# State-space layer with gated output, then forget-gate attention with gated output

A Trainium2 kernel in Tile, and a series of changes to it. Each change is traced through the code, then its result is given.

The kernel runs two modulated layers on 1024 tokens of width 1024, kept feature-major in eight strips of 128 partitions. Projections split each operand into a high and a low `F32R` part and accumulate three products in PSUM tiles. The first layer sends its strips through the DRAM tiles `u_d`, `z_d` and `y_d`; the second writes `v_d`, `k_d`, `q_d` and `f_d`, then takes each head's scores, softmax and values in chunks of 256 queries. Modulation columns in `mod` come from one `gemv` per column on the Vector engine, with the weight rows loaded on the `Q` queue. Pool slots and tracked reads and writes of tiles give the waits between engines, while `tc.issue_after` only fixes the order within one queue.

## The inputs

The reference program's inputs, by name, type and shape:

~~~text
x: float32 [1, 1024, 1024]
c: float32 [1, 1024]
a_norm_g: float32 [1, 1024]
a_mod_w: float32 [1, 1024, 3072]
a_mod_b: float32 [1, 3072]
a_w_in: float32 [1, 1024, 2048]
a_log_dt: float32 [1, 64]
a_A_re: float32 [1, 64, 64]
a_A_im: float32 [1, 64, 64]
a_B_re: float32 [1, 64, 64, 16]
a_B_im: float32 [1, 64, 64, 16]
a_C_re: float32 [1, 64, 16, 64]
a_C_im: float32 [1, 64, 16, 64]
a_D: float32 [1, 1024]
a_w_glu: float32 [1, 1024, 1024]
a_b_glu: float32 [1, 1024]
a_w_out: float32 [1, 1024, 1024]
kv_norm_g: float32 [1024]
kv_mod_w: float32 [1024, 2048]
kv_mod_b: float32 [2048]
kv_w: float32 [1024, 2064]
kv_f_bias: float32 [16]
k_norm_g: float32 [64]
b_norm_g: float32 [1, 1024]
b_mod_w: float32 [1, 1024, 3072]
b_mod_b: float32 [1, 3072]
b_w_in: float32 [1, 1024, 2048]
q_norm_g: float32 [1, 64]
b_w_out: float32 [1, 1024, 1024]
~~~

## The kernel

This version passes the check below. Parts that the changes do not touch are left out, as marked.

~~~python
import itertools
import math
from contextlib import ExitStack
import numpy as np
import concourse.bass as bass
import concourse.tile as tile
from concourse import mybir
from concourse.bass_utils import run_bass_kernel_spmd
from concourse.masks import make_identity
F32 = mybir.dt.float32
F32R = mybir.dt.float32r
BF16 = mybir.dt.bfloat16
AF = mybir.ActivationFunctionType
ALU = mybir.AluOpType
PSUM = bass.MemoryType.PSUM
DRAM = bass.MemoryType.DRAM
P = 128
D = 1024
KT = D // P
L = 1024
NG = 64
GC = 16
NS = 64
TC = 8
NCH = L // TC
NH = 16
HD = 64
HL = L // 2
EPS = 1e-6
BIG = 1e30
MAGIC = 12582912.0
LOOK = 2
U_FIRST = 4
F_ROWS, Z_END = 2, 2
Z_FIRST, Z_STEP = 8, 2
ORDER = ((0, 0), (0, 1), (0, 2), (0, 3), (1, 0), (1, 1), (1, 2), (1, 3))
OUT_SEQ = ((0, 0), (1, 0), (0, 1), (1, 1), (2, 0), (2, 1), (3, 0), (3, 1),
           (4, 0), (5, 0), (6, 0), (7, 0), (6, 1), (7, 1), (4, 1), (5, 1))
PI_LO = 3.1415925
def trunk(tc, a, out):
    nc = tc.nc
    V, S, G, T, Q = nc.vector, nc.scalar, nc.gpsimd, nc.tensor, nc.sync
    top = ExitStack()
    with top:
        cst = top.enter_context(tc.tile_pool(name="cst", bufs=1))
        wpool = top.enter_context(tc.tile_pool(name="wpool", bufs=2))
        apool = top.enter_context(tc.tile_pool(name="apool", bufs=1))
        dram = top.enter_context(tc.tile_pool(name="dram", bufs=1, space=DRAM))
        pj = top.enter_context(tc.tile_pool(name="pj", bufs=2, space=PSUM))
        modx = ExitStack()
        modp = modx.enter_context(tc.tile_pool(name="modp", bufs=2, side="right"))
        def ctile(shape, nm, dt=F32):
            return cst.tile(shape, dt, name=nm, tag=nm)
# ... lines 54 to 62 left out
        c_b = modp.tile([P, D], F32, name="c_b", tag="c_b", bufs=1)
# ... lines 64 to 70 left out
        def weight_strip(src, shape, l_eng=None, pool=None):
            raw = (pool or wpool).tile(shape, F32, name="w_raw", tag="w_raw", bufs=2 if pool else 1)
            Q.dma_start(out=raw, in_=src)
            hi = wpool.tile(shape, F32R, name="w_hi", tag="w_hi")
            lo = wpool.tile(shape, F32R, name="w_lo", tag="w_lo")
            split(raw, hi, lo, None, l_eng)
            return hi, lo
        def copy_on(eng, o, i):
            if eng is S:
                S.activation(o, i, AF.Copy)
            elif eng is G:
                G.tensor_scalar(out=o, in0=i, scalar1=1.0, scalar2=0.0, op0=ALU.mult, op1=ALU.add)
            else:
                V.tensor_copy(out=o, in_=i)
        def split(x, hi, lo, h_eng=None, l_eng=None):
            copy_on(h_eng or S, hi, x)
            (l_eng or V).tensor_tensor(out=lo, in0=x, in1=hi.bitcast(F32), op=ALU.subtract)
        def act_tiles(more=0):
            return [[[apool.tile([P, HL + more * i], F32R, name=f"a{p}{k}_{i}", tag=f"a{p}{k}_{i}") for i in range(2)]
                     for k in range(KT)] for p in "HL"]
        def project_part(ps, w, act, half, ks, k0=0, k1=KT - 1):
            for k in ks:
                for n, (wt, at) in enumerate(((0, 0), (0, 1), (1, 0))):
                    T.matmul(ps, w[wt][:, k, :], act[at][k][half], start=(k == k0 and n == 0), stop=(k == k1 and n == 2))
        def project(w, act, half, nm):
            ps = pj.tile([P, HL], F32, name="pj_" + nm, tag="pj")
            project_part(ps, w, act, half, range(KT))
            return ps
        def project_late(w, act, nm):
            ps = [pj.tile([P, HL], F32, name=f"pj_{nm}{i}", tag="pj") for i in range(2)]
            for ks in (range(KT - 1), range(KT - 1, KT)):
                for i in range(2):
                    project_part(ps[i], w, act, i, ks)
            return ps
        S.activation(c_b, c_b, AF.Silu)
        mod = ctile([P, 64], "mod")
        def gemv(mw, n):
            V.tensor_tensor_reduce(out=mw, in0=mw, in1=c_b, scale=1.0, scalar=0.0,
                                   op0=ALU.mult, op1=ALU.add, accum_out=mod[:, n:n + 1])
        mod_next, mod_held = [2 * KT], []
        def mod_load(behind):
            n = mod_next[0]
            if n < 64:
                mw = mwp.tile([P, D], F32, name="modw", tag="modw")
                with tc.issue_after(behind):
                    Q.dma_start(out=mw, in_=a["modw"][n])
                mod_held.append((n, mw))
                mod_next[0] += 1
        def mod_take(behind, keep=0):
            while len(mod_held) > keep:
                n, mw = mod_held.pop(0)
                with tc.issue_after(behind):
                    gemv(mw, n)
        def mod_bias(lo, hi, nm):
            t = ctile([P, hi - lo], nm)
            V.tensor_tensor(out=t, in0=mod[:, lo:hi], in1=vec["modb"][:, lo:hi], op=ALU.add)
            return t
        def mod_scale(lo, hi, g, nm):
            t = mod_bias(lo, hi, nm)
            V.scalar_tensor_tensor(out=t, in0=t, scalar=1.0, in1=g, op0=ALU.add, op1=ALU.mult)
            V.tensor_scalar(out=t, in0=t, scalar1=-0.5, scalar2=None, op0=ALU.mult)
            return t
        def neg2_rsqrt(v, r, ps, o):
            S.activation(v, ps, AF.Identity, bias=eps_t)
            S.activation(r, v, AF.Ln)
            S.activation(r, r, AF.Exp, scale=-0.5)
            V.tensor_tensor(out=v, in0=v, in1=r, op=ALU.mult)
            V.tensor_tensor(out=v, in0=v, in1=r, op=ALU.mult)
            V.scalar_tensor_tensor(out=o, in0=v, scalar=-3.0, in1=r, op0=ALU.add, op1=ALU.mult)
        def modulated(x, k, i, s, sh, act, pool=None, l_eng=None):
            sl = slice(HL * i, HL * i + HL)
            h = pool.tile([P, HL], F32, name="hmod", tag="hmod", bufs=2) if pool else x[k][:, sl]
            S.activation(act[0][k][i], x[k][:, sl], AF.Identity, scale=s[:, k:k + 1], bias=sh[:, k:k + 1])
            V.tensor_scalar(out=h, in0=x[k][:, sl], scalar1=s[:, k:k + 1], scalar2=sh[:, k:k + 1], op0=ALU.mult, op1=ALU.add)
            (l_eng or V).tensor_tensor(out=act[1][k][i], in0=h, in1=act[0][k][i].bitcast(F32), op=ALU.subtract)
        z_d = dram.tile([D, 2, HL], F32, name="z_d", tag="z_d")
        u_d = dram.tile([D, TC, NCH], F32, name="u_d", tag="u_d")
        y_d = dram.tile([KT, P, 8 * NCH], F32, name="y_d", tag="y_d")
        def y_rows(e):
            return y_d[e].rearrange("(i c) (g k) -> (c g) i k", c=GC, k=NCH)
        l0 = ExitStack()
        with l0:
            s5 = l0.enter_context(tc.tile_pool(name="s5", bufs=1, reuse_waits="tile"))
            x0x = ExitStack()
            xp = x0x.enter_context(tc.tile_pool(name="xp", bufs=1, reuse_waits="tile"))
            pj0 = x0x.enter_context(tc.tile_pool(name="pj0", bufs=1, space=PSUM, reuse_waits="tile"))
            tmp = x0x.enter_context(tc.tile_pool(name="s5tmp", bufs=1, reuse_waits="tile"))
            are = tmp.tile([P, NG], F32, name="are")
            aim = tmp.tile([P, NG], F32, name="aim")
            ldt = tmp.tile([NG, 1], F32, name="ldt")
# ... lines 161 to 164 left out
            def tt(o, x, y, op, eng=V):
                return eng.tensor_tensor(out=o, in0=x, in1=y, op=op).ins
            def mul(o, x, y, eng=V):
                return tt(o, x, y, ALU.mult, eng)
            def halves(nm, top_v, bot_v):
                t = (tmp if nm[0] == "s" else s5).tile([P, 1], F32, name=nm, tag=nm)
                G.memset(t[0:64], top_v)
                G.memset(t[64:128], bot_v)
                return t
# ... lines 174 to 179 left out
            ebase = tmp.tile([P, NG], F32, name="ebase")
            G.memset(ebase, e32)
            def exp_exact(o, y, t, base):
                G.tensor_tensor(out=o, in0=base, in1=y, op=ALU.pow)
                V.tensor_scalar(out=t, in0=y, scalar1=ecorr, scalar2=1.0, op0=ALU.mult, op1=ALU.add)
                mul(o, o, t)
            dt1 = tmp.tile([NG, 1], F32, name="dt1")
            dt1t = tmp.tile([NG, 1], F32, name="dt1t")
            exp_exact(dt1, ldt, dt1t, ebase[0:NG, 0:1])
            ddt = tmp.tile([NG, NG], F32, name="ddt")
            V.tensor_scalar(out=ddt, in0=ident[0:NG, 0:NG], scalar1=dt1, scalar2=None, op0=ALU.mult)
            onest = tmp.tile([NG, P], F32, name="onest")
            G.memset(onest, 1.0)
            dps = pj0.tile([P, NG], F32, name="dps", tag="dps")
            T.matmul(dps[:, 0:NG], onest, ddt, start=True, stop=True)
            dt = tmp.tile([P, NG], F32, name="dt")
            V.tensor_copy(out=dt, in_=dps[:, 0:NG])
            t0 = tmp.tile([P, NG], F32, name="t0")
            mag = tmp.tile([P, NG], F32, name="mag")
            adt = tmp.tile([P, NG], F32, name="adt")
            adt1 = tmp.tile([P, NG], F32, name="adt1")
            mul(adt, are, dt)
            exp_exact(mag, adt, adt1, ebase)
            q2 = q2x = modp.tile([P, L], F32, name="q2x", tag="q2x", bufs=1)
# ... lines 204 to 209 left out
            u01 = [[pj0.tile([P, HL], F32, name=f"u{e}_{c}", tag=f"u{e}_{c}") for c in range(2)] for e in range(2)]
            def mod_tile(n):
                mw = xp.tile([P, D], F32, name="mwx", tag="xw", bufs=7)
                d = Q.dma_start(out=mw, in_=a["modw"][n])
                gemv(mw, n)
                return d
            CH = ((0, 0, 512), (1, 0, 256), (1, 256, 514))
            TOK = (0, 512, 768)
            def in_part(ps, w, c, ks):
                i, c0, c1 = CH[c]
                for k in ks:
                    for n, (wt, at) in enumerate(((0, 0), (0, 1), (1, 0))):
                        m = T.matmul(ps[:, 0:c1 - c0], w[wt][:, k, :], act[at][k][i][:, c0:c1],
                                     start=(k == 0 and n == 0), stop=(k == KT - 1 and n == 2)).ins
                return m
            wu = pj.tile([P, HL], F32, name="wu", tag="pj")
            for _ in range(18):
                T.matmul(wu[:, 0:P], onesm, onesm, start=True, stop=True)
            mps = [pj.tile([P, HL], F32, name=f"msx{i}", tag="pj") for i in range(2)]
            for k in range(KT):
                mod_tile(8 + k)
                xt = xp.tile([P, L], F32, name="xt", tag="xw", bufs=7)
# ... lines 232 to 241 left out
                sq = xp.tile([P, L], F32, name="sqx", tag="sqx", bufs=2)
# ... lines 243 to 249 left out
            raw2 = wpool.tile([P, KT, P], F32, name="w_raw", tag="w_raw", bufs=1)
            Q.dma_start(out=raw2, in_=a["a_w_in"][2])
            w2 = [xp.tile([P, KT, P], F32R, name=f"w2{i}", tag=f"w2{i}") for i in range(2)]
            split(raw2, *w2)
            for k in range(KT):
                last_mod = mod_tile(k)
                hi, b = act[0][k][1][:, HL:], vec["modb"][:, k:k + 1]
                m = mod[:, k:k + 1].broadcast_to([P, 2])
                S.activation(hi, m, AF.Identity, bias=b)
                last_lo = V.scalar_tensor_tensor(out=act[1][k][1][:, HL:], in0=m, scalar=b, in1=hi.bitcast(F32),
                                                 op0=ALU.add, op1=ALU.subtract).ins
            with tc.issue_after(sq_end):
                S.preload_act_table_set("natural_log_exp_and_others")
            vx = xp.tile([P, L], F32, name="vx")
            for i in range(2):
                sl = slice(HL * i, HL * i + HL)
                neg2_rsqrt(vx[:, sl], q2[:, sl], mps[i], q2[:, sl])
            def chunk(w, c, nm):
                ps = pj.tile([P, HL], F32, name=f"{nm}_{c}", tag="pj")
                return ps, in_part(ps, w, c, range(KT))
            def width(c):
                return 512 if c == 0 else 256
            def u_norm(ps, c, pool=None):
                et = (pool or s5).tile([P, HL], F32, name="et", tag="et", bufs=2 if pool else 3)
                n = width(c)
                V.tensor_tensor(out=et[:, 0:n], in0=ps[:, 0:n], in1=q2[:, TOK[c]:TOK[c] + n], op=ALU.mult)
                return et
            def u_strip(e, w=None, done=(), ets=()):
                w = w or weight_strip(a["a_w_in"][e], [P, KT, P])
                ut = s5.tile([P, TC, NCH], F32, name="ut", tag="ut")
                bi = s5.tile([P, 1], F32, name="bi", tag="bi", bufs=3)
                for c in (2, 0, 1):
                    et, m = None, None
                    if c < 2 and ets:
                        et = ets[c]
                    else:
                        ps, m = (done[c], None) if c < 2 and done else chunk(w, c, f"u{e}")
                        if c == 2:
                            V.tensor_copy(out=bi, in_=ps[:, 256:257])
                        et = u_norm(ps, c)
                    n, k0 = width(c), TOK[c] // TC
                    S.activation(ut[:, :, k0:k0 + n // TC].rearrange("p j k -> p k j"),
                                 et[:, 0:n].rearrange("p (k j) -> p k j", j=TC), AF.Identity, bias=bi)
                    if c == 1:
                        Q.dma_start(out=u_d[P * e:P * e + P], in_=ut)
                    yield m
            def z_strip(e):
                w = weight_strip(a["a_w_in"][8 + e], [P, KT, P], l_eng=V)
                ez = [s5.tile([P, TC, 64], F32, name=f"ez{i}", tag="et", bufs=3) for i in range(2)]
# ... lines 299 to 316 left out
            th = tmp.tile([P, 8, NG], F32, name="th")
# ... lines 318 to 320 left out
            ta, tb = (tmp.tile([P, 8, NG], F32, name=f"ang{i}") for i in range(2))
# ... lines 322 to 336 left out
            ylo = s5.tile([P, NG, 16], F32, name="ylo", tag="ylo")
            xhi = s5.tile([P, NG, 8], F32, name="xhi", tag="xhi")
# ... lines 339 to 345 left out
            def st(nm, w=NG):
                return s5.tile([P, w], F32, name=nm, tag=nm)
            pwr = s5.tile([P, NG, 8], F32, name="pwr")
            pwi = s5.tile([P, NG, 8], F32, name="pwi")
            mul(pwr[:, :, 0], mag, cs)
            mul(pwi[:, :, 0], mag, sn)
            def cmul(orr, oi, xr, xi, yr, yi, u, w, eng=V):
                mul(u, xr, yr, eng)
                mul(w, xi, yi, eng)
                tt(orr, u, w, ALU.subtract, eng)
                mul(u, xr, yi, eng)
                mul(w, xi, yr, eng)
                tt(oi, u, w, ALU.add, eng)
            pu = tmp.tile([P, NG, 8], F32, name="pu")
            pw = tmp.tile([P, NG, 8], F32, name="pw")
            minb = [s5.tile([P, 8, 8, GC], F32, name="minb0")]
# ... lines 362 to 367 left out
            rvr = s5.tile([P, NG, 7], F32, name="rvr")
            rvi = s5.tile([P, NG, 7], F32, name="rvi")
# ... lines 370 to 376 left out
            den = tmp.tile([P, NG], F32, name="den")
            cr = tmp.tile([P, NG], F32, name="cr")
            ci = tmp.tile([P, NG], F32, name="ci")
            nr = tmp.tile([P, NG], F32, name="nr")
# ... lines 381 to 393 left out
            bb1 = s5.tile([P, NG + 1, GC], F32, name="bb", tag="bb")
            bb = bb1[:, 0:NG]
            G.memset(bb1[:, NG], 0.0)
            bbs = s5.tile([P, NG, GC], F32, name="bbs", tag="bbs")
            x1m = s5.tile([P, NG, GC], F32, name="x1m", tag="x1m")
            x2m = s5.tile([P, NG, GC], F32, name="x2m", tag="x2m")
# ... lines 400 to 405 left out
            cis = tmp.tile([P, NG], F32, name="cis")
# ... lines 407 to 415 left out
            dsk = s5.tile([P, 2 * KT], F32, name="dsk")
# ... lines 417 to 419 left out
            idg = s5.tile([P, GC], F32, name="idg")
            V.tensor_reduce(out=idg, in_=ident.rearrange("p (q r) -> p r q", r=32)[:, 0:GC], op=ALU.add, axis=mybir.AxisListType.X)
            x0x.close()
            s5ps = l0.enter_context(tc.tile_pool(name="s5ps", bufs=1, space=PSUM, reuse_waits="tile"))
            sbm = l0.enter_context(tc.tile_pool(name="sbm", bufs=2, reuse_waits="tile"))
            sb = l0.enter_context(tc.tile_pool(name="sb", bufs=2, reuse_waits="tile"))
            minb.append(sbm.tile([P, 8, 8, GC], F32, name="minb1", tag="minb1", bufs=1))
            G.memset(minb[1], 0.0)
            dT = sb.tile([P, 8, NCH], F32, name="dT", tag="dT", bufs=1)
            G.memset(dT[:, :, 0:1], 0.0)
            def big(nm, bufs=2):
                return sb.tile([P, 8, NCH], F32, name=nm, tag=nm, bufs=bufs)
            def swap_halves(o, x, q=S):
                for hh in range(2):
                    q.dma_start(out=o[64 * hh:64 * hh + 64], in_=x[64 - 64 * hh:128 - 64 * hh])
# ... lines 435 to 446 left out
            def products(e, hb, st):
                if hb == 0:
                    st["moa"] = sbm.tile([P, 8, 9, GC], F32, name="moa", tag="moa")
                    dd = st["dd"] = sbm.tile([P, 2, GC], F32, name="dd", tag="dd", bufs=1)
                    sh = [P, 2, GC]
                    mul(dd, dsk[:, 2 * e:2 * e + 2].unsqueeze(2).broadcast_to(sh), idg.unsqueeze(1).broadcast_to(sh))
                    st["min"] = sbm.tile([P, 8, P], F32, name="min_", tag="min_", bufs=1)
# ... lines 454 to 456 left out
                wm = st["wm"] = sbm.tile([P, 4, GC, TC], F32, name="wm", tag="wm", bufs=1)
                tm = sbm.tile([P, 4, GC, 7], F32, name="tm", tag="tm", bufs=1)
# ... lines 459 to 466 left out
                tm2 = sbm.tile([P, 4, 8, GC], F32, name="tm2", tag="tm", bufs=1)
# ... lines 468 to 470 left out
            def turn_in(hb, st):
                ps = s5ps.tile([P, 4, P], F32, name="pin", tag="pin", bufs=1)
                for g in range(4):
                    end = T.transpose(out=ps[:, g, :], in_=st["wm"][:, g].rearrange("p c j -> p (c j)"), identity=ident).ins
                S.activation(st["min"][:, 4 * hb:4 * hb + 4], ps, AF.Copy)
                return end
            def taps(e, hb, st):
                if hb == 0:
                    st["pk"] = s5ps.tile([P, 2, P], F32, name="pk", tag="pk", bufs=1)
# ... lines 480 to 487 left out
            def toeplitz(e, st):
                pk = st["pk"]
                kev = sbm.tile([GC, 8, 8, GC], F32, name="kev", tag="kev", bufs=1)
                for q in range(4):
                    S.activation(kev[:, q:8:4].rearrange("c h m d -> c h (m d)"), pk[32 * q:32 * q + GC], AF.Copy)
                mi = minb[e % 2]
                for j in range(8):
                    Q.dma_start(out=mi[j:P:8, :, j:8, :], in_=kev[:, :, 0:8 - j, :])
            def load_u(e, st):
                st["uu"] = sb.tile([P, 8, NCH], F32, name="uu", tag="uu")
                loaded.append(Q.dma_start(out=st["uu"], in_=u_d[P * e:P * e + P].rearrange("(g c) j k -> (c j) g k", c=GC)).ins)
            def states_in(e, st):
                v1, v2 = big("v1"), big("v2")
                st["v"] = v1, v2
                for hb in range(2):
                    vp_ = s5ps.tile([P, 4, P], F32, name="vps", tag="vps", bufs=2)
                    for g in range(4):
                        end = T.matmul(vp_[:, g, :], st["min"][:, 4 * hb + g, :], st["uu"][:, 4 * hb + g, :], start=True, stop=True).ins
                    S.activation(v1[:, 4 * hb:4 * hb + 4], vp_, AF.Copy)
                swap_halves(v2, v1)
                return end
# ... lines 509 to 522 left out
            def rotate_back(st):
                (r2, r3), (cT, sT), r1 = st.pop("r"), st.pop("tab"), st["r1"]
                mul(r1, cT, r2)
                mul(sT, sT, r3)
                return tt(r1, r1, sT, ALU.subtract)
            def states_out(e, st):
                r1, moa, uu, mi = st["r1"], st["moa"], st["uu"], minb[e % 2]
                yb = big("r1")
                for hb in range(2):
                    py = s5ps.tile([P, 4, P], F32, name="py", tag="py", bufs=2)
# ... lines 533 to 542 left out
            strips = itertools.chain(*[u_strip(e) for e in range(U_FIRST, KT)], *[z_strip(e) for e in range(KT)])
            def behind(i):
                return ExitStack() if order[i] is None else tc.issue_after(order[i])
            def ve(f, *xs):
                with behind(0):
                    order[0] = f(*xs)
            def te(f, *xs):
                with behind(1):
                    order[1] = f(*xs)
            def unit(n=1):
                for _ in range(n):
                    te(lambda: next(strips, order[1]))
# ... lines 555 to 569 left out
            for e in range(KT):
# ... lines 571 to 583 left out
                ve(rotate_back, a_)
                if more:
                    toeplitz(e + 1, b_)
                    ve(tables, e + 1, b_)
                if e % 2 == 0 or not more:
                    unit(1 if more else 2)
                if e + 2 < KT:
                    ve(products, e + 2, 0, c_)
                te(states_out, e, a_)
            unit(99)
            def part(t, i):
                return t[:, :, 64 * i:64 * i + 64]
            def jk(t):
                return t.rearrange("p (j k) -> p j k", j=TC)
            def kj(t):
                return t.rearrange("p (k j) -> p j k", j=TC)
            def split_part(y, k, i):
                S.activation(jk(act[0][k][i]), part(y, i), AF.Copy)
                V.tensor_tensor(out=jk(act[1][k][i]), in0=part(y, i), in1=jk(act[0][k][i].bitcast(F32)), op=ALU.subtract)
            act = act_tiles()
            yls = []
            for k in range(KT):
                pool, tag = ((s5, "bb"), (s5, "bbs"), (s5, "x1m"), (s5, "x2m"), (sbm, "min_"), (s5, "ut"), (sb, "uu"), (sb, "uu"))[k]
                yls.append(pool.tile([P, TC, NCH], F32, name=f"yl{k}", tag=tag, bufs=2 if tag == "uu" else 1))
# ... lines 608 to 612 left out
            for i in range(2):
                split_part(yls[KT - 1], KT - 1, i)
            wg = [weight_strip(a["a_w_glu"][e], [P, KT, P], V) for e in range(2)]
            psg = project_late(wg[0], act, "g0_")
        x1_d = dram.tile([D, L], F32, name="x1_d", tag="x1_d")
        mwp = modx.enter_context(tc.tile_pool(name="mwp", bufs=4, side="right", reuse_waits="tile"))
        lx = ExitStack()
        xnp = lx.enter_context(tc.tile_pool(name="xnp", bufs=1, side="right", reuse_waits="tile"))
        x1 = [xnp.tile([P, L], F32, name=f"x1_{k}", tag=f"x1_{k}") for k in range(KT)]
        l0b = ExitStack()
        wvx = ExitStack()
        with l0b:
            ypx = ExitStack()
            yp = ypx.enter_context(tc.tile_pool(name="yp", bufs=1, reuse_waits="tile"))
            wk = l0b.enter_context(tc.tile_pool(name="wk", bufs=2, side="right", reuse_waits="tile"))
            yd = {}
            q2p = yp.tile([P, 2, TC, 64], F32, name="q2p")
            S.activation(q2p, q2x.rearrange("p (h k j) -> p h j k", h=2, j=TC), AF.Copy)
            yt = [yp.tile([P, TC, NCH], F32, name=f"yt{k}", tag=f"yt{k}") for k in range(KT)]
            for e, i in [(e, i) for e in range(KT - 2) for i in range(2)] + [(e, i) for i in range(2) for e in (KT - 2, KT - 1)]:
                if i == 0 and e >= 2:
                    wg.append(weight_strip(a["a_w_glu"][e], [P, KT, P], V, wk))
                sl = slice(HL * i, HL * i + HL)
                zt = wk.tile([P, HL], F32, name="zt2", tag="zt2")
                zs = wk.tile([P, HL], F32, name="zs", tag="zs")
                sg = wk.tile([P, HL], F32, name="sg", tag="sg")
                with tc.issue_after(last_y):
                    last_q = Q.dma_start(out=zt, in_=z_d[P * e:P * e + P, i]).ins
                    if i == 0:
                        last_q = Q.dma_start(out=yt[e], in_=y_rows(e)).ins
                mod_load(last_q)
                V.tensor_tensor(out=jk(zt), in0=jk(zt), in1=q2p[:, i], op=ALU.mult)
                if e == 0:
                    sg_end = S.activation(sg, psg[i], AF.Sigmoid, bias=vec["b_glu"][:, 0:1]).ins
                with tc.issue_after(sg_end):
                    S.activation(zs, zt, AF.Sigmoid, bias=biz[:, e:e + 1])
                V.scalar_tensor_tensor(out=zs, in0=zt, scalar=biz[:, e:e + 1], in1=zs, op0=ALU.add, op1=ALU.mult)
                if e:
                    ps = project(wg[e], act, i, f"g{e}_{i}")
                    S.activation(sg, ps, AF.Sigmoid, bias=vec["b_glu"][:, e:e + 1])
                V.tensor_tensor(out=zs, in0=sg, in1=zs, op=ALU.mult)
# ... lines 654 to 660 left out
            wv = wvx.enter_context(tc.tile_pool(name="wv", bufs=2, reuse_waits="tile"))
            psa = top.enter_context(tc.tile_pool(name="psa", bufs=3, space=PSUM, side="right", reuse_waits="tile"))
            psb = top.enter_context(tc.tile_pool(name="psb", bufs=3, space=PSUM, side="right", reuse_waits="tile"))
            gate_a = mod_bias(16, 24, "gate_a")
            held, acc, seen = {}, [None] * 2, [0, 0]
            for e, i in OUT_SEQ:
# ... lines 667 to 671 left out
                xr = wk.tile([P, HL], F32, name="xr", tag="zt2")
# ... lines 673 to 678 left out
                sq = wk.tile([P, HL], F32, name="sq1", tag="sg" if seen[i] else "zs" if i else "acc", bufs=1 if seen[i] == 0 and i == 0 else 2)
# ... lines 680 to 684 left out
                else:
# ... lines 686 to 688 left out
                    mps = pj.tile([P, HL], F32, name=f"ms1_{i}", tag="pj")
                    T.matmul(mps, onesm, acc[i], start=True, stop=False)
                    T.matmul(mps, onesm, sq, start=False, stop=True)
                    v, r = wk.tile([P, HL], F32, name="rv1", tag="zs"), wk.tile([P, HL], F32, name="rr1", tag="sg")
                    neg2_rsqrt(v, r, mps, q2[:, sl])
                seen[i] += 1
        v_d = dram.tile([L, NH, 2 * HD], F32, name="v_d", tag="v_d")
        k_d = dram.tile([2, D, L], F32, name="k_d", tag="k_d")
        q_d = dram.tile([2, D, L], F32, name="q_d", tag="q_d")
        f_d = dram.tile([NH, L], F32, name="f_d", tag="f_d")
        l1a = ExitStack()
        with l1a:
            hp = l1a.enter_context(tc.tile_pool(name="hp", bufs=2, reuse_waits="tile"))
            nhalf = hp.tile([P, 4], F32, name="nhalf", tag="nhalf", bufs=1)
            G.memset(nhalf, -0.5)
            s_kv = mod_scale(32, 40, vec["kv_g"], "s_kv")
            sh_kv = mod_bias(24, 32, "sh_kv")
            act = act_tiles()
            for i in range(2):
                sl = slice(HL * i, HL * i + HL)
# ... lines 709 to 712 left out
            def wide(src, f_src=None):
                raw = wv.tile([P, KT, 256], F32, name="wvr", tag="wvr", bufs=1)
                wide_dma.append(Q.dma_start(out=raw, in_=src).ins)
                wh = wv.tile([P, KT, 256 + NH], F32R, name="wvh", tag="wvh")
                wl = wv.tile([P, KT, 256 + NH], F32R, name="wvl", tag="wvl")
                S.activation(wh[:, :, 0:256], raw, AF.Copy)
                V.tensor_tensor(out=wl[:, :, 0:256], in0=raw, in1=wh[:, :, 0:256].bitcast(F32), op=ALU.subtract)
                if f_src is not None:
                    rf = wv.tile([P, KT, NH], F32, name="rf", tag="rf", bufs=1)
# ... lines 722 to 724 left out
            def token_tile(w, t, nv=256):
                wh, wl = w
                ps = psa.tile([P, 512], F32, name="tkps", tag="psa")
                i, c0 = t // 4, P * (t % 4)
                n = 0
                for k in range(KT):
                    hh, ll = act[0][k][i][:, c0:c0 + P], act[1][k][i][:, c0:c0 + P]
                    for at, wt in ((hh, wh), (hh, wl), (ll, wh)):
                        T.matmul(ps[:, 0:nv], at, wt[:, k, 0:nv], start=(n == 0), stop=(n == 3 * KT - 1))
                        n += 1
                return ps
            flog = wv.tile([P, KT, NH], F32, name="flog", tag="flog", bufs=1)
            def v_tile(qd, w, t):
                nv = 256 + (NH if qd == 0 else 0)
                ps = token_tile(w, t, nv)
                vt = wv.tile([P, 4, 2, HD], F32R, name="vt", tag="vt")
                pv = ps[:, 0:256].rearrange("p (h d) -> p h d", d=HD)
                S.activation(vt[:, :, 0, :], pv, AF.Copy)
                vl = V.tensor_tensor(out=vt[:, :, 1, :], in0=pv, in1=vt[:, :, 0, :].bitcast(F32), op=ALU.subtract).ins
                if qd == 0:
                    V.tensor_copy(out=flog[:, t, :], in_=ps[:, 256:nv])
                Q.dma_start(out=v_d[P * t:P * t + P, 4 * qd:4 * qd + 4, :], in_=vt.rearrange("p h a d -> p h (a d)").bitcast(F32))
                return vl
            def qk_tile(w, t):
                ps = token_tile(w, t)
                sq = hp.tile([P, 4, HD], F32, name="hsq", tag="hsq")
                ms = hp.tile([P, 4], F32, name="hms", tag="hms", bufs=3)
                pv = ps[:, 0:256].rearrange("p (h d) -> p h d", d=HD)
                S.activation(sq, pv, AF.Square)
                V.tensor_reduce(out=ms, in_=sq, op=ALU.add, axis=mybir.AxisListType.X)
                G.tensor_scalar(out=ms, in0=ms, scalar1=1.0 / HD, scalar2=EPS, op0=ALU.mult, op1=ALU.add)
                G.tensor_tensor(out=ms, in0=ms, in1=nhalf, op=ALU.pow)
                nt = hp.tile([P, 4, HD], F32, name="hnt", tag="hnt", bufs=5)
                last_nt.append(V.tensor_tensor(out=nt, in0=pv, in1=ms.unsqueeze(2).broadcast_to([P, 4, HD]), op=ALU.mult).ins)
                return nt
            def qk_half(nts, gain, pr0, i, dst):
                for pp in range(2):
                    tr = psb.tile([P, 4, P], F32, name="trps", tag="psb")
# ... lines 763 to 765 left out
                    kh = hp.tile([P, HL], F32R, name="kh", tag="kh")
                    kl = hp.tile([P, HL], F32R, name="kl", tag="kl")
# ... lines 768 to 772 left out
            def forget_gates():
                last = 0.0
                for i in range(2):
                    ft = hp.tile([NH, HL], F32, name="ft", tag="kh")
                    fa = hp.tile([NH, HL], F32, name="fa", tag="kl")
                    ps = psb.tile([P, 512], F32, name="fps", tag="psb")
                    for t in range(4):
                        T.transpose(out=ps[0:NH, P * t:P * t + P], in_=flog[:, 4 * i + t, :], identity=ident)
                    S.activation(ft, ps[0:NH, :], AF.Identity, bias=fb_t)
                    V.scalar_tensor_tensor(out=fa, in0=ft, scalar=-1.0, in1=ft, op0=ALU.mult, op1=ALU.max)
                    S.activation(fa, fa, AF.Exp, scale=-1.0)
                    S.activation(fa, fa, AF.Ln, bias=one_t[0:NH])
                    V.scalar_tensor_tensor(out=fa, in0=ft, scalar=0.0, in1=fa, op0=ALU.min, op1=ALU.subtract)
                    V.tensor_tensor_scan(out=ft, data0=one_t[0:NH].broadcast_to([NH, HL]), data1=fa,
                                         initial=last, op0=ALU.mult, op1=ALU.add)
                    last = ft[:, HL - 1:HL]
                    Q.dma_start(out=f_d[:, HL * i:HL * i + HL], in_=ft)
            qgm = ctile([P, 1], "qgm")
            V.tensor_scalar(out=qgm, in0=vec["qg"], scalar1=-HD ** -0.5, scalar2=None, op0=ALU.mult)
            for j, job in enumerate(("v0", "v2", "k0", "k2", "q0", "q2")):
                kind, n0 = job[0], int(job[1])
                if job == "q0":
# ... lines 795 to 797 left out
                    gate_b = mod_bias(56, 64, "gate_b")
                    V.tensor_scalar(out=gate_b, in0=gate_b, scalar1=0.5, scalar2=None, op0=ALU.mult)
                    act = act_tiles()
                    for i in range(2):
                        for k in range(KT):
# ... lines 803 to 806 left out
                    at0 = top.enter_context(tc.tile_pool(name="at0", bufs=2, side="right", reuse_waits="tile"))
                    o_t = [at0.tile([P, L], F32, name=f"o_t{e}", tag=f"o_t{e}", bufs=1) for e in range(2)]
# ... lines 809 to 811 left out
                for i in range(2):
                    for d in range(2):
# ... lines 814 to 823 left out
                        if kind != "v":
                            gain = vec["kg"] if kind == "k" else qgm
                            qk_half(nts, gain, 2 * (n0 + d), i, k_d if kind == "k" else q_d)
                if job == "v0":
                    forget_gates()
# ... lines 829 to 831 left out
        op = top.enter_context(tc.tile_pool(name="op", bufs=1, reuse_waits="tile"))
        o_t += [op.tile([P, L], F32, name=f"o_t{e}", tag=f"o_t{e}") for e in range(2, KT)]
        at_ = top.enter_context(tc.tile_pool(name="at", bufs=2, reuse_waits="tile"))
        msk = at0.tile([P, P], BF16, name="msk", tag="msk", bufs=1)
        G.memset(msk, 0.0)
        G.affine_select(out=msk, in_=msk, compare_op=ALU.is_ge, fill=BIG, base=0, pattern=[[-1, P]], channel_multiplier=1)
        idb = at0.tile([P, P], BF16, name="idb", tag="idb", bufs=1)
        V.tensor_copy(out=idb, in_=ident)
        def head(n):
            kk = at0.tile([P, 2, L], F32R, name="kk", tag="kk")
            for r in range(2):
                G.dma_start(out=kk[HD * r:HD * r + HD], in_=k_d[:, HD * n:HD * n + HD, :].rearrange("a d t -> d a t"))
            qs = at0.tile([P, L], F32R, name="qs", tag="qs")
            for r in range(2):
                G.dma_start(out=qs[HD * r:HD * r + HD], in_=q_d[r, HD * n:HD * n + HD, :])
            vhl = at0.tile([P, KT, P], F32R, name="vhl", tag="vhl")
            G.dma_start(out=vhl, in_=v_d[:, n, :].rearrange("(t p) f -> p t f", p=P))
            fb = at0.tile([P, L], F32, name="fb", tag="fb")
            Q.dma_start(out=fb, in_=f_d[n:n + 1, :].broadcast_to([P, L]))
            return kk, qs, vhl, fb
        def z_strips_b():
            w = weight_strip(a["b_wz"][0], [P, KT, P], l_eng=G)
            for p in range(KT):
                w1 = weight_strip(a["b_wz"][p + 1], [P, KT, P], l_eng=G) if p + 1 < KT else None
                for i in range(2):
                    sl = slice(HL * i, HL * i + HL)
                    ps = pj.tile([P, HL], F32, name=f"zb{p}_{i}", tag="pj")
                    for k in range(KT):
                        project_part(ps, w, act, i, (k,))
                        yield
                    S.activation(o_t[p][:, sl], ps, AF.Tanh, scale=0.5)
                    V.scalar_tensor_tensor(out=o_t[p][:, sl], in0=o_t[p][:, sl], scalar=1.0, in1=ps, op0=ALU.add, op1=ALU.mult)
                w = w1
        def scores(hd, c):
            kk, qs, vhl, fb = hd
            prs = []
            for qi in range(2):
                i = 2 * c + qi
                nk = P * (i + 1)
                qsl = qs[:, P * i:P * i + P]
                pr = (at0 if c < 2 else at_).tile([P, 256 * c + 256], F32, name="pr", tag=f"pr{c}")
                mx = None
                cut = nk if nk <= 512 else max(nk - 512, 512) if nk != 640 else 384
                for lo, hi in ((0, cut), (cut, nk))[:2 if nk > 512 else 1]:
                    w_ = hi - lo
                    wm_ = max(w_, 256)
                    last = hi == nk
                    sp = psb.tile([P, 512], F32, name="sp", tag="psb")
                    T.matmul(sp[:, 0:wm_], qsl, kk[:, 0, lo:lo + wm_], start=True, stop=False)
                    T.matmul(sp[:, 0:wm_], qsl, kk[:, 1, lo:lo + wm_], start=False, stop=not last)
                    if last:
                        T.matmul(sp[:, w_ - P:w_], idb, msk, start=False, stop=True)
                    m0, mx = mx, at0.tile([P, 1], F32, name="mx", tag="mx", bufs=8)
                    V.tensor_tensor_reduce(out=pr[:, lo:hi], in0=sp[:, 0:w_], in1=fb[:, lo:hi], scale=1.0,
                                           scalar=3e38 if m0 is None else m0, op0=ALU.add, op1=ALU.min, accum_out=mx)
                sm = at0.tile([P, 1], F32, name="sm", tag="sm", bufs=8)
                S.activation(pr[:, 0:nk], pr[:, 0:nk], AF.Exp, scale=-1.0, bias=mx, accum_out=sm)
                V.reciprocal(out=sm, in_=sm)
                G.tensor_scalar(out=pr[:, 0:nk], in0=pr[:, 0:nk], scalar1=sm, scalar2=0.0,
                                op0=ALU.mult, op1=ALU.add)
                prs.append(pr)
            return prs
        def values(n, hd, c, prs):
            kk, qs, vhl, fb = hd
            p, h = n // 2, n % 2
            hs = slice(64 * h, 64 * h + 64)
            os_ = slice(64 * (1 - h), 64 * (1 - h) + 64)
            nb = 2 * c + 2
            ov = pj.tile([P, 256], F32, name="ov", tag="pj")
            for b0 in range(0, nb, 4):
                b1 = min(b0 + 4, nb)
                pth = at_.tile([P, 4, 256], F32R, name="pth", tag="pth")
                ptl = at_.tile([P, 4, 256], F32R, name="ptl", tag="ptl")
                if b1 == nb:
                    G.memset(pth[:, b1 - b0 - 1, 0:P].bitcast(F32), 0.0)
                    G.memset(ptl[:, b1 - b0 - 1, 0:P].bitcast(F32), 0.0)
                for qi in range(2):
                    m = min(b1, 2 * c + qi + 1) - b0
                    tp = psa.tile([P, 4, P], F32, name="tp", tag="psa")
                    for b in range(m):
                        T.transpose(out=tp[:, b, :], in_=prs[qi][:, P * (b0 + b):P * (b0 + b) + P], identity=ident)
                    dst = slice(P * qi, P * qi + P)
                    S.activation(pth[:, 0:m, dst], tp[:, 0:m, :], AF.Copy)
                    V.tensor_tensor(out=ptl[:, 0:m, dst], in0=tp[:, 0:m, :],
                                    in1=pth[:, 0:m, dst].bitcast(F32), op=ALU.subtract)
                for b in range(b0, b1):
                    T.matmul(ov, vhl[:, b, :], pth[:, b - b0, :], start=(b == 0), stop=False)
                    end = T.matmul(ov, vhl[:, b, :], ptl[:, b - b0, :], start=False, stop=(b == nb - 1)).ins
            ob = at_.tile([P, 256], F32, name="ob", tag="ob")
            S.activation(ob[hs], ov[os_], AF.Copy)
            if (p, c // 2) not in ocs:
                ocs[p, c // 2] = at_.tile([P, HL], F32, name="oc", tag="oc", bufs=3)
            cl = slice(256 * (c % 2), 256 * (c % 2) + 256)
            V.tensor_tensor(out=ocs[p, c // 2][hs, cl], in0=ov[hs], in1=ob[hs], op=ALU.add)
            return end
# ... lines 927 to 931 left out
        def ahead(j):
            n, c = steps[j]
            for m in (n, n + 1):
                if m < NH and m not in hds:
                    hds[m] = head(m)
            return scores(hds[n], c)
        wf, parked, act2, done = {}, {}, [], set((k, 0) for k in range(KT - 2))
        def split_o(k, i):
            split(o_t[k][:, HL * i:HL * i + HL], act2[0][k][i], act2[1][k][i])
        def residual(e, i, park=False):
            xr = at_.tile([P, HL], F32, name="xr2", tag="park" if park else "oc", bufs=2 if park else 3)
            Q.dma_start(out=xr, in_=x1_d[P * e:P * e + P, HL * i:HL * i + HL])
            return xr
        def gated(ps, e, xr):
            V.scalar_tensor_tensor(out=xr, in0=ps, scalar=gate_b[:, e:e + 1], in1=xr, op0=ALU.mult, op1=ALU.add)
        def final(ps, e, i):
            xr = parked.pop((e, i)) if (e, i) in parked else residual(e, i)
            gated(ps, e, xr)
            Q.dma_start(out=out[P * e:P * e + P, HL * i:HL * i + HL], in_=xr)
        def f_tile(e, i, pool=None):
            return (pool or pj).tile([P, HL], F32, name=f"f{e}_{i}", tag="psb" if pool else "pj")
        def wf_(e):
            if e not in wf:
                wf[e] = weight_strip(a["b_w_out"][e], [P, KT, P], G if e < 2 else V)
            return wf[e]
# ... lines 957 to 984 left out
        def some_fill(m):
            for _ in range(m):
                next(fill, None)
# ... lines 988 to 1018 left out
def pack(inp):
    f = {k: np.asarray(v) for k, v in inp.items()}
    def strips(w, n=P):
        m = w.shape[1]
        return w.reshape(KT, P, m // n, n).transpose(2, 1, 0, 3)
    def cols(v):
        return v.reshape(-1, P).T
# ... lines 1026 to 1032 left out
    d = dict(
# ... lines 1034 to 1043 left out
        D=np.pad(f["a_D"].reshape(KT, 2, 4, GC).transpose(2, 3, 0, 1), ((0, 0), (0, 32 - GC), (0, 0), (0, 0))).reshape(P, 2 * KT),
# ... lines 1045 to 1051 left out
def kernel(**inputs):
    import concourse.bacc as bacc
    arrays = pack(inputs)
    nc = bacc.Bacc("TRN2", target_bir_lowering=False, num_devices=1, dynamic_dma_scratch_size=8192)
    aps = {k: nc.dram_tensor(k, v.shape, mybir.dt.from_np(v.dtype), kind="ExternalInput").ap() for k, v in arrays.items()}
    out = nc.dram_tensor("out_0_dram", (D, L), F32, kind="ExternalOutput").ap()
    with tile.TileContext(nc, schedule_with_timeline_sim=True) as tc:
        trunk(tc, aps, out)
    r = run_bass_kernel_spmd(nc, [arrays], core_ids=[0])
    return np.ascontiguousarray(np.asarray(r.results[0]["out_0_dram"]).T).reshape(1, L, D)
~~~

## The check

Each version is built for the chip and then run in the instruction-level simulator with its race detector on. The run must end, and the outputs must be finite and agree with the reference within bounds. A version can fail by a data race (a PSUM bank conflict among them), a semaphore race, a deadlock, NaN or inf, wrong values, a read of memory that it has not written, or a refusal by the build. The simulator fills memory that was never written with NaN and refuses most reads of bytes that still belong to an earlier tile. Tile gives a tile its slot at its first write; tiles of one tag take their slots in the order in which the code first writes them, while other ready work may be reordered; a deadlock over slots is found when the kernel is built.

## Change 1, to the kernel above

~~~diff
--- before.py
+++ after.py
@@ -629,6 +629,7 @@
             q2p = yp.tile([P, 2, TC, 64], F32, name="q2p")
             S.activation(q2p, q2x.rearrange("p (h k j) -> p h j k", h=2, j=TC), AF.Copy)
             yt = [yp.tile([P, TC, NCH], F32, name=f"yt{k}", tag=f"yt{k}") for k in range(KT)]
+            last_q = last_y
             for e, i in [(e, i) for e in range(KT - 2) for i in range(2)] + [(e, i) for i in range(2) for e in (KT - 2, KT - 1)]:
                 if i == 0 and e >= 2:
                     wg.append(weight_strip(a["a_w_glu"][e], [P, KT, P], V, wk))
@@ -636,10 +637,11 @@
                 zt = wk.tile([P, HL], F32, name="zt2", tag="zt2")
                 zs = wk.tile([P, HL], F32, name="zs", tag="zs")
                 sg = wk.tile([P, HL], F32, name="sg", tag="sg")
-                with tc.issue_after(last_y):
+                with tc.issue_after(last_q):
                     last_q = Q.dma_start(out=zt, in_=z_d[P * e:P * e + P, i]).ins
                     if i == 0:
-                        last_q = Q.dma_start(out=yt[e], in_=y_rows(e)).ins
+                        with tc.issue_after(last_q):
+                            last_q = Q.dma_start(out=yt[e], in_=y_rows(e)).ins
                 mod_load(last_q)
                 V.tensor_tensor(out=jk(zt), in0=jk(zt), in1=q2p[:, i], op=ALU.mult)
                 if e == 0:
~~~

The change starts `last_q` at `last_y` and queues each `zt` and `yt[e]` load behind the load before it, rather than all behind `last_y`. Two things are to be checked: whether the chained queue order can be met alongside the slot waits of `zt2`, `w_raw` and `modw`, and whether every `z_d` and `y_d` read still follows the writes of the bytes it reads.

`last_q` starts as `last_y` and then holds each load in turn, so the 16 `zt` loads and 8 `yt` loads form one line in code order, and every new edge runs from an earlier load to a later one. The slot waits run the same way. `zt2` has two slots, and the readers that free one use `q2p`, `biz`, `sg_end` and tiles of their own iteration. A `w_raw` slot is freed by the split into that strip's `w_hi` and `w_lo`, which need the strip two before it released, and the list puts both halves of strips 4 and 5 ahead of strips 6 and 7. A `modw` load goes behind `last_q` but never becomes `last_q`, so no link passes through its four slots. No edge points backward, and no circle closes.

`z_d` and `y_d` are tiles of the `dram` pool. The reads `z_d[P * e:P * e + P, i]` and `y_rows(e)` keep the same bytes and the same tracked dependency on their writers, because `issue_after` adds an order and removes no wait. Through the line, every load also still stands behind `last_y`.

Verdict: it passes the check.

Result: the version passed the check.

## Change 2, to the kernel above

~~~diff
--- before.py
+++ after.py
@@ -108,9 +108,9 @@
             V.tensor_tensor_reduce(out=mw, in0=mw, in1=c_b, scale=1.0, scalar=0.0,
                                    op0=ALU.mult, op1=ALU.add, accum_out=mod[:, n:n + 1])
         mod_next, mod_held = [2 * KT], []
-        def mod_load(behind):
+        def mod_load(behind, end=5 * KT):
             n = mod_next[0]
-            if n < 64:
+            if n < end:
                 mw = mwp.tile([P, D], F32, name="modw", tag="modw")
                 with tc.issue_after(behind):
                     Q.dma_start(out=mw, in_=a["modw"][n])
@@ -586,7 +586,7 @@
                     toeplitz(e + 1, b_)
                     ve(tables, e + 1, b_)
                 if e % 2 == 0 or not more:
-                    unit(1 if more else 2)
+                    unit(1 if more else 3)
                 if e + 2 < KT:
                     ve(products, e + 2, 0, c_)
                 te(states_out, e, a_)
@@ -619,6 +619,7 @@
         lx = ExitStack()
         xnp = lx.enter_context(tc.tile_pool(name="xnp", bufs=1, side="right", reuse_waits="tile"))
         x1 = [xnp.tile([P, L], F32, name=f"x1_{k}", tag=f"x1_{k}") for k in range(KT)]
+        psa = top.enter_context(tc.tile_pool(name="psa", bufs=3, space=PSUM, side="right", reuse_waits="tile"))
         l0b = ExitStack()
         wvx = ExitStack()
         with l0b:
~~~

The change gives `mod_load` a default limit of `5 * KT`, raises the last `unit` count from 2 to 3, and opens a `psa` pool before `l0b`. Two things are to be checked: whether all PSUM pools open together, counting each one named `psa`, fit the eight banks, and whether every `mod` column that `mod_bias` reads, through column 63, has been written by a `gemv`.

The printed PSUM pools open from `l0b` onward are `pj` with two slots, `psb` with three, and two pools named `psa`. The line inside `l0b` binds `psa` again, and both printed `psa.tile` calls, in `token_tile` and in `values`, come after it. Slots belong to the tags of tiles drawn, and the earlier pool has none drawn, so the tiles need 2 + 3 + 3 = 8 banks. The larger `unit` count only takes a strip step early; `next(strips, order[1])` has a default and `unit(99)` takes the rest.

`mod` has 64 columns, and its one printed writer is `accum_out=mod[:, n:n + 1]` in `gemv`. The `mod_tile` loops write columns 8 to 15 and 0 to 7. Every other index comes from `mod_held`, which `mod_load` fills from `mod_next` = 16 upward while `n < end`.

With `end` = 40 the last index appended is 39, and any further call does nothing. Columns 40 to 63 never get a `gemv`. At job `q0`, `gate_b = mod_bias(56, 64, "gate_b")` reads eight of those unwritten columns of `mod`.

Verdict: it reads memory that it has not written, or goes out of bounds.

Result: the version read memory that it had not written, or went out of bounds.

~~~text
RuntimeError: Attempt to read data for sbuf tensor mod_89 (id: 13) accessed memory that's uninitialized
~~~

## Change 3, to the kernel above

~~~diff
--- before.py
+++ after.py
@@ -695,7 +695,7 @@
         v_d = dram.tile([L, NH, 2 * HD], F32, name="v_d", tag="v_d")
         k_d = dram.tile([2, D, L], F32, name="k_d", tag="k_d")
         q_d = dram.tile([2, D, L], F32, name="q_d", tag="q_d")
-        f_d = dram.tile([NH, L], F32, name="f_d", tag="f_d")
+        f_d = dram.tile([2, NH, L], F32, name="f_d", tag="f_d")
         l1a = ExitStack()
         with l1a:
             hp = l1a.enter_context(tc.tile_pool(name="hp", bufs=2, reuse_waits="tile"))
@@ -786,7 +786,10 @@
                     V.tensor_tensor_scan(out=ft, data0=one_t[0:NH].broadcast_to([NH, HL]), data1=fa,
                                          initial=last, op0=ALU.mult, op1=ALU.add)
                     last = ft[:, HL - 1:HL]
-                    Q.dma_start(out=f_d[:, HL * i:HL * i + HL], in_=ft)
+                    fh = hp.tile([NH, HL], F32R, name="fh", tag="fh", bufs=1)
+                    split(ft, fh, fa)
+                    Q.dma_start(out=f_d[0, :, HL * i:HL * i + HL], in_=fh.bitcast(F32))
+                    Q.dma_start(out=f_d[1, :, HL * i:HL * i + HL], in_=fa)
             qgm = ctile([P, 1], "qgm")
             V.tensor_scalar(out=qgm, in0=vec["qg"], scalar1=-HD ** -0.5, scalar2=None, op0=ALU.mult)
             for j, job in enumerate(("v0", "v2", "k0", "k2", "q0", "q2")):
@@ -832,23 +835,26 @@
         op = top.enter_context(tc.tile_pool(name="op", bufs=1, reuse_waits="tile"))
         o_t += [op.tile([P, L], F32, name=f"o_t{e}", tag=f"o_t{e}") for e in range(2, KT)]
         at_ = top.enter_context(tc.tile_pool(name="at", bufs=2, reuse_waits="tile"))
-        msk = at0.tile([P, P], BF16, name="msk", tag="msk", bufs=1)
+        msk = at0.tile([P, 5 * P], F32, name="msk", tag="msk", bufs=1)
         G.memset(msk, 0.0)
-        G.affine_select(out=msk, in_=msk, compare_op=ALU.is_ge, fill=BIG, base=0, pattern=[[-1, P]], channel_multiplier=1)
-        idb = at0.tile([P, P], BF16, name="idb", tag="idb", bufs=1)
-        V.tensor_copy(out=idb, in_=ident)
+        G.affine_select(out=msk[:, 4 * P:], in_=msk[:, 4 * P:], compare_op=ALU.is_ge, fill=BIG, base=0, pattern=[[-1, P]],
+                        channel_multiplier=1)
+        q1 = [at0.tile([HD + 2, L], F32R, name=f"q1_{i}", tag=f"q1_{i}", bufs=1) for i in range(2)]
+        for q in q1:
+            G.memset(q[HD:HD + 2].bitcast(F32), 1.0)
         def head(n):
+            rows = slice(HD * n, HD * n + HD)
             kk = at0.tile([P, 2, L], F32R, name="kk", tag="kk")
-            for r in range(2):
-                G.dma_start(out=kk[HD * r:HD * r + HD], in_=k_d[:, HD * n:HD * n + HD, :].rearrange("a d t -> d a t"))
+            G.dma_start(out=kk[0:HD], in_=k_d[:, rows, :].rearrange("a d t -> d a t"))
+            G.dma_start(out=kk[HD:P, 0], in_=k_d[0, rows, :])
+            Q.dma_start(out=kk[HD:HD + 2, 1].bitcast(F32), in_=f_d[:, n, :])
             qs = at0.tile([P, L], F32R, name="qs", tag="qs")
             for r in range(2):
-                G.dma_start(out=qs[HD * r:HD * r + HD], in_=q_d[r, HD * n:HD * n + HD, :])
+                G.dma_start(out=qs[HD * r:HD * r + HD], in_=q_d[r, rows, :])
+            Q.dma_start(out=q1[n % 2][0:HD].bitcast(F32), in_=q_d[0, rows, :])
             vhl = at0.tile([P, KT, P], F32R, name="vhl", tag="vhl")
             G.dma_start(out=vhl, in_=v_d[:, n, :].rearrange("(t p) f -> p t f", p=P))
-            fb = at0.tile([P, L], F32, name="fb", tag="fb")
-            Q.dma_start(out=fb, in_=f_d[n:n + 1, :].broadcast_to([P, L]))
-            return kk, qs, vhl, fb
+            return kk, qs, vhl, q1[n % 2]
         def z_strips_b():
             w = weight_strip(a["b_wz"][0], [P, KT, P], l_eng=G)
             for p in range(KT):
@@ -863,7 +869,7 @@
                     V.scalar_tensor_tensor(out=o_t[p][:, sl], in0=o_t[p][:, sl], scalar=1.0, in1=ps, op0=ALU.add, op1=ALU.mult)
                 w = w1
         def scores(hd, c):
-            kk, qs, vhl, fb = hd
+            kk, qs, vhl, q1_ = hd
             prs = []
             for qi in range(2):
                 i = 2 * c + qi
@@ -878,11 +884,10 @@
                     last = hi == nk
                     sp = psb.tile([P, 512], F32, name="sp", tag="psb")
                     T.matmul(sp[:, 0:wm_], qsl, kk[:, 0, lo:lo + wm_], start=True, stop=False)
-                    T.matmul(sp[:, 0:wm_], qsl, kk[:, 1, lo:lo + wm_], start=False, stop=not last)
-                    if last:
-                        T.matmul(sp[:, w_ - P:w_], idb, msk, start=False, stop=True)
+                    T.matmul(sp[:, 0:wm_], q1_[:, P * i:P * i + P], kk[0:HD + 2, 1, lo:lo + wm_], start=False, stop=True)
+                    mk = msk[:, 5 * P - w_:] if last else msk[:, 0:w_]
                     m0, mx = mx, at0.tile([P, 1], F32, name="mx", tag="mx", bufs=8)
-                    V.tensor_tensor_reduce(out=pr[:, lo:hi], in0=sp[:, 0:w_], in1=fb[:, lo:hi], scale=1.0,
+                    V.tensor_tensor_reduce(out=pr[:, lo:hi], in0=sp[:, 0:w_], in1=mk, scale=1.0,
                                            scalar=3e38 if m0 is None else m0, op0=ALU.add, op1=ALU.min, accum_out=mx)
                 sm = at0.tile([P, 1], F32, name="sm", tag="sm", bufs=8)
                 S.activation(pr[:, 0:nk], pr[:, 0:nk], AF.Exp, scale=-1.0, bias=mx, accum_out=sm)
@@ -892,7 +897,7 @@
                 prs.append(pr)
             return prs
         def values(n, hd, c, prs):
-            kk, qs, vhl, fb = hd
+            vhl = hd[2]
             p, h = n // 2, n % 2
             hs = slice(64 * h, 64 * h + 64)
             os_ = slice(64 * (1 - h), 64 * (1 - h) + 64)
~~~

The change carries the forget gates into the score matmul as high and low rows of `kk` against ones in `q1`, and adds the causal mask from a wider `msk` on the Vector engine. Two things are to be checked: whether the second matmul reads only `kk` and `q1` rows written for its own head, and whether each `msk` slice puts the triangle on the diagonal block alone.

`head(n)` draws a new `kk` and loads rows 0 to 63 of both planes, rows 64 to 127 of plane 0, and rows 64 and 65 of plane 1 from `f_d[:, n, :]`, the two parts made by `split(ft, fh, fa)`. `kk[0:HD + 2, 1, lo:lo + wm_]` ends at row 65, short of the unwritten rows. `q1[n % 2]` holds that head's high q above two rows of 1.0, so the product adds the low k term and both gate parts; only low times low is gone. `q1` is rewritten two heads later. `ORDER` finishes one head's four chunks before the next, and `ahead` calls `head(n + 1)` at head n, after the `scores` of head n - 1, so the tracked write-after-read holds the load back.

`msk` has 640 columns, zero except the triangle in 512 to 639. Segments are `nk` wide up to 512, then 384+256, 512+256, 512+384 and 512+512. A last segment takes columns 640 - `w_` to 639, which puts the triangle on its final 128 keys, the diagonal block. Any other takes columns 0 to `w_` - 1, all below 512 and zero.

Verdict: it passes the check.

Result: the version passed the check.
